# Transformer block: gated windowed and dilated attention, learned merge, output projection

A Trainium2 kernel in Tile, and a series of changes to it. Each change is traced through the code, then its result is given.

The kernel normalises x in `x_tile`, transposes it into fp16 high and low halves `XH` and `XL`, and runs fourteen attention units of sixteen steps each. A step projects 128 tokens on TensorE, normalises q and k, and runs the blocks whose keys are complete: scores, exponentials on ScalarE, transposed probabilities and the value product. Most weight loads and gate projections, and the maxima for later phases, are placed between steps through the `at` table. Finished outputs are gated and kept in DRAM, then split into `YH` and `YL`, merged with sigmoid gates, and projected into `out`. Semaphores and slot releases come from the tracked reads and writes of tiles, and the tiles of one tag are first written in code order.

## The inputs

The reference program's inputs, by name, type and shape:

~~~text
x: float32 [1, 2048, 1024]
norm_gain: float32 [1, 1024]
w_in: float32 [1, 1024, 8448]
q_norm_a: float32 [1, 64]
k_norm_a: float32 [1, 64]
q_norm_b: float32 [1, 64]
k_norm_b: float32 [1, 64]
sink_a: float32 [1, 8]
rel_bias: float32 [32, 32]
w_branch_a: float32 [1, 512, 1024]
w_branch_b: float32 [1, 512, 1024]
b_merge: float32 [1, 2, 1024]
w_out: float32 [1, 1024, 1024]
~~~

## The kernel

This version passes the check below.

~~~python
from contextlib import ExitStack
import numpy as np
import concourse.bass as bass
import concourse.bass_isa as bass_isa
import concourse.tile as tile
from concourse import mybir
from concourse.masks import make_identity
F32 = mybir.dt.float32
F16 = mybir.dt.float16
I32 = mybir.dt.int32
AF = mybir.ActivationFunctionType
OP = mybir.AluOpType
AX = mybir.AxisListType
PSUM = bass.MemoryType.PSUM
DRAM = bass.MemoryType.DRAM
S = 2048
D = 1024
NT = S // 128
NCH = D // 128
HD = 64
EPS = 1e-6
DIL = (1, 4, 16)
QKE = 2.0 ** -22
PSC = 2.0 ** 14
VSC = 2.0 ** -20
def unit_order():
    us = [("A", 0, 0)]
    for p in range(4):
        us.append(("B", p, 1))
        if p == 0:
            us.append(("A", 1, 0))
        us.append(("B", p, 2))
        us.append(("B", p, 0))
    return us
UNITS = unit_order()
NU = len(UNITS)
N_BIAS_A = 384
N_BIAS_B = 256
def block_kernel(tc, x, w_units, w_gate, w_mrg, w_out, gain, qkg, sink, bias_a, bias_b, b_merge, out):
    nc = tc.nc
    V = nc.vector
    A = nc.scalar
    G = nc.gpsimd
    T = nc.tensor
    es = ExitStack()
    cst = es.enter_context(tc.tile_pool(name="cst", bufs=1))
    xs = ExitStack()
    xp = xs.enter_context(tc.tile_pool(name="xp", bufs=1, side="right"))
    wp = es.enter_context(tc.tile_pool(name="wp", bufs=2))
    sm = es.enter_context(tc.tile_pool(name="sm", bufs=4))
    us = es.enter_context(tc.tile_pool(name="us", bufs=1))
    ubuf = us.tile([128, 192], F32, name="ubuf")
    ucount = [0]
    def ucol():
        ucount[0] += 1
        return ubuf[:, ucount[0] - 1:ucount[0]]
    dr = es.enter_context(tc.tile_pool(name="dr", bufs=1, space=DRAM))
    idf = cst.tile([128, 128], F32, name="idf")
    make_identity(nc, idf[:])
    idh = cst.tile([128, 128], F16, name="idh")
    V.tensor_copy(idh[:], idf[:])
    XH = xp.tile([128, NCH, S], F16, name="XH")
    XL = xp.tile([128, NCH, S], F16, name="XL")
    def pow2(mx, name):
        m = sm.tile([128, 1], F32, name="pw_m")
        V.tensor_scalar(m[:], mx, 2.0 ** -14, None, OP.max)
        p = sm.tile([128, 1], F32, name="pw_p")
        V.tensor_scalar(p[:].bitcast(I32), m[:].bitcast(I32), 0x7F800000, None, OP.bitwise_and)
        r = sm.tile([128, 1], F32, name="pw_r")
        V.reciprocal(r[:], p[:])
        s = ucol()
        inv = ucol()
        V.tensor_scalar(s[:], r[:], 2.0 ** 14, None, OP.mult)
        V.tensor_scalar(inv[:], p[:], 2.0 ** -14, None, OP.mult)
        return s, inv
    def allmax(mx):
        r = sm.tile([128, 1], F32, name="am")
        G.partition_all_reduce(r[:], mx, 128, bass_isa.ReduceOp.max)
        return r
    wtiles = {}
    def raw_tile():
        return wp.tile([128, NCH, 384], F32, name="wraw", bufs=1)
    def w_load(u):
        raw = raw_tile()
        src = w_units[u] if u < NU else w_mrg[u - NU]
        nc.sync.dma_start(out=raw[:], in_=src)
        wtiles[u] = [raw]
    def norm_scale(raw, junk, n, name):
        sq = sm.tile([128, 4], F32, name="wsq")
        for i in range(4):
            c = slice(2 * i, 2 * i + 2)
            A.activation(junk[:, c, :n], raw[:, c, :n], AF.Square, accum_out=sq[:, i:i + 1])
        m = sm.tile([128, 1], F32, name="wm1")
        V.tensor_reduce(m[:], sq[:], AX.X, OP.add)
        m = allmax(m[:])
        V.tensor_scalar(m[:], m[:], 2.0 ** -28, None, OP.max)
        p = sm.tile([128, 1], F32, name="pw_p")
        V.tensor_scalar(p[:].bitcast(I32), m[:].bitcast(I32), -0.5, float(0x5F3759DF), OP.mult, OP.add)
        V.tensor_scalar(p[:].bitcast(I32), p[:].bitcast(I32), 0x7F800000, None, OP.bitwise_and)
        s = ucol()
        inv = ucol()
        V.tensor_scalar(s[:], p[:], 2.0 ** 14, None, OP.mult)
        V.reciprocal(inv[:], s[:])
        return s, inv
    def w_scale(u):
        raw = wtiles[u][0]
        n = 384 if u < NU else 256
        wh = wp.tile([128, NCH, 384], F16, name="wh")
        wl = wp.tile([128, NCH, 384], F16, name="wl")
        s, inv = norm_scale(raw, wl, n, f"u{u}")
        wtiles[u] += [s, inv, wh, wl]
    def w_split(u, parts=(0, 1, 2, 3)):
        n = 384 if u < NU else 256
        raw, s, inv, wh, wl = wtiles[u]
        for i in parts:
            c = slice(2 * i, 2 * i + 2)
            A.activation(wh[:, c, :n], raw[:, c, :n], AF.Copy, scale=s[:])
            V.scalar_tensor_tensor(wl[:, c, :n], raw[:, c, :n], s[:], wh[:, c, :n], OP.mult, OP.subtract)
    main = ExitStack()
    qk = main.enter_context(tc.tile_pool(name="qk", bufs=3))
    gb = qk.tile([128, D], F32, name="qk")
    nc.sync.dma_start(out=gb[:], in_=gain.broadcast_to([128, D]))
    gmx = sm.tile([128, 1], F32, name="gmx")
    V.tensor_reduce(gmx[:], gb[:], AX.X, OP.max, apply_absolute_value=True)
    sx, ix = pow2(gmx[:], "x")
    V.tensor_scalar(sx[:], sx[:], 2.0 ** -5, None, OP.mult)
    V.tensor_scalar(ix[:], ix[:], 2.0 ** 5, None, OP.mult)
    V.tensor_scalar(gb[:], gb[:], sx[:], None, OP.mult)
    qg = cst.tile([128, 4, HD], F32, name="qg")
    nc.sync.dma_start(out=qg[:], in_=qkg.broadcast_to([128, 4, HD]))
    GT, ISIG, NSIG = [], [], []
    for b in range(2):
        g = cst.tile([128, HD], F32, name=f"g{b}")
        V.scalar_tensor_tensor(g[:], qg[:, 2 * b, :], -(HD ** -0.5), qg[:, 2 * b + 1, :], OP.mult, OP.mult)
        m = sm.tile([128, 1], F32, name="gm")
        V.tensor_reduce(m[:], g[:], AX.X, OP.max, apply_absolute_value=True)
        s, i = pow2(m[:], f"g{b}")
        V.tensor_scalar(g[:], g[:], s[:], 2.0 ** -14, OP.mult, OP.mult)
        isig = ucol()
        nsig = ucol()
        V.tensor_scalar(isig[:], i[:], 2.0 ** -8, None, OP.mult)
        V.tensor_scalar(nsig[:], s[:], -(2.0 ** 8), None, OP.mult)
        GT.append(g)
        ISIG.append(isig)
        NSIG.append(nsig)
    snk = cst.tile([128, 8], F32, name="snk")
    nc.sync.dma_start(out=snk[:], in_=sink.broadcast_to([128, 8]))
    nsnk = cst.tile([128, 8], F32, name="nsnk")
    V.tensor_scalar(nsnk[:], snk[:], -1.0, None, OP.mult)
    bmt = cst.tile([128, 16], F32, name="bmt")
    nc.sync.dma_start(out=bmt[:], in_=b_merge)
    def rsqrt(a, r, n, pool=False):
        y = sm.tile([128, 8], F32, name="rs_y")
        t = sm.tile([128, 8], F32, name="rs_t")
        yv, tv = y[:, :n], t[:, :n]
        V.tensor_scalar(yv.bitcast(I32), a.bitcast(I32), -0.5, float(0x5F3759DF), OP.mult, OP.add)
        for i in range(3):
            if pool:
                G.tensor_tensor(tv, yv, yv, OP.mult)
                G.tensor_tensor(tv, tv, a, OP.mult)
                G.tensor_scalar(tv, tv, -0.5, 1.5, OP.mult, OP.add)
                G.tensor_tensor(r if i == 2 else yv, tv, yv, OP.mult)
                continue
            V.tensor_tensor(tv, yv, yv, OP.mult)
            V.scalar_tensor_tensor(tv, tv, -0.5, a, OP.mult, OP.mult)
            V.scalar_tensor_tensor(r if i == 2 else yv, tv, 1.5, yv, OP.add, OP.mult)
    zd = [dr.tile([2, S, 132], F32, name=f"zd{p}") for p in range(4)]
    ytd = [dr.tile([128, S], F32, name=f"ytd{c}") for c in range(8)]
    gtd = [dr.tile([128, S], F32, name=f"gtd{c}") for c in range(8)]
    ymx = us.tile([128, 32], F32, name="ymx")
    wk = main.enter_context(tc.tile_pool(name="wk", bufs=2))
    bp = main.enter_context(tc.tile_pool(name="bp", bufs=2))
    pj_p = main.enter_context(tc.tile_pool(name="pj", bufs=2, space=PSUM))
    qt_p = main.enter_context(tc.tile_pool(name="qt", bufs=1, space=PSUM))
    s_p = main.enter_context(tc.tile_pool(name="sp", bufs=2, space=PSUM))
    pt_p = main.enter_context(tc.tile_pool(name="pt", bufs=2, space=PSUM))
    pv_p = main.enter_context(tc.tile_pool(name="pv", bufs=1, space=PSUM))
    def x_tile(t):
        xt = wk.tile([128, D], F32, name="zz")
        nc.sync.dma_start(out=xt[:], in_=x[128 * t:128 * t + 128, :])
        jk = wk.tile([128, D], F16, name="ya")
        ss = sm.tile([128, 1], F32, name="xss")
        A.activation(jk[:], xt[:], AF.Square, accum_out=ss[:])
        a = sm.tile([128, 1], F32, name="xa")
        V.tensor_scalar(a[:], ss[:], 1.0 / D, EPS, OP.mult, OP.add)
        r = sm.tile([128, 1], F32, name="xr")
        rsqrt(a[:], r[:], 1)
        G.tensor_scalar(xt[:], xt[:], r[:], None, OP.mult)
        G.tensor_tensor(xt[:], xt[:], gb[:], OP.mult)
        for h in range(2):
            ps = pt_p.tile([128, 4, 128], F32, name="pt")
            for c in range(4):
                cc = 4 * h + c
                T.transpose(ps[:, c, :], xt[:, 128 * cc:128 * cc + 128], idf[:])
            hi = XH[:, 4 * h:4 * h + 4, 128 * t:128 * t + 128]
            A.activation(hi, ps[:], AF.Copy)
            V.tensor_tensor(XL[:, 4 * h:4 * h + 4, 128 * t:128 * t + 128], ps[:], hi, OP.subtract)
    def xview(X, g, r, c, aligned):
        d = DIL[g]
        v = X[:].rearrange("p c (j d) -> p c d j", d=d)[:, :, r, :]
        if aligned:
            return v[:, :, 128 * c:128 * c + 128]
        if c == 0:
            L = S // d
            w = wk.tile([128, NCH, 128], F16, name="xw", bufs=2)
            G.tensor_copy(w[:, :, 0:64], v[:, :, L - 64:L])
            G.tensor_copy(w[:, :, 64:128], v[:, :, 0:64])
            return w
        return v[:, :, 128 * c - 64:128 * c + 64]
    class Unit:
        pass
    def unit_begin(u):
        un = Unit()
        un.kind, un.idx, un.g = UNITS[u]
        un.u = u
        s, inv, wh, wl = wtiles[u][1:5]
        un.wh, un.wl = wh, wl
        sig = sm.tile([128, 1], F32, name="sig")
        V.tensor_tensor(sig[:], s[:], sx[:], OP.mult)
        un.eps = ucol()
        V.tensor_tensor(un.eps[:], sig[:], sig[:], OP.mult)
        V.tensor_scalar(un.eps[:], un.eps[:], EPS * QKE, None, OP.mult)
        un.wsc = ucol()
        V.tensor_tensor(un.wsc[:], inv[:], ix[:], OP.mult)
        V.tensor_scalar(un.wsc[:], un.wsc[:], 2.0 ** 6, None, OP.mult)
        if un.kind == "A":
            un.nq, un.nk, un.nv = 4, 1, 1
            un.bias = bp.tile([128, 4, N_BIAS_A], F32, name="ba", bufs=1)
            nc.sync.dma_start(out=un.bias[:], in_=bias_a[un.idx])
            V.tensor_scalar(un.bias[:], un.bias[:], NSIG[0][:], None, OP.mult)
            un.L = S
        else:
            un.nq, un.nk, un.nv = 2, 2, 2
            un.bias = bp.tile([128, 2, N_BIAS_B], F32, name="bb")
            nc.sync.dma_start(out=un.bias[:], in_=bias_b[un.idx, un.g])
            V.tensor_scalar(un.bias[:], un.bias[:], NSIG[1][:], None, OP.mult)
            un.L = S // DIL[un.g]
        un.br = 0 if un.kind == "A" else 1
        un.v = {}
        return un
    def proj(un, r, c, aligned):
        ps = pj_p.tile([128, 384], F32, name="pj")
        i = 0
        xh = xview(XH, un.g, r, c, aligned)
        xl = xview(XL, un.g, r, c, aligned)
        for ch in range(NCH):
            for lhs, rhs in ((xh, un.wh), (xh, un.wl), (xl, un.wh)):
                T.matmul(ps[:], lhsT=lhs[:, ch, :], rhs=rhs[:, ch, :], start=(i == 0), stop=(i == 23))
                i += 1
        return ps
    def norm(un, ps, r, c, aligned):
        nq, nk, nv = un.nq, un.nk, un.nv
        nh = nq + nk
        w = nh * HD
        psq = ps[:, :w].rearrange("p (h e) -> p h e", e=HD)
        psv = ps[:, w:w + nv * HD].rearrange("p (h e) -> p h e", e=HD)
        rw = wk.tile([128, 5, HD], F32, name="rw", bufs=4)
        A.activation(rw[:, :nh, :], psq, AF.Copy)
        if aligned or c or un.kind == "A":
            vt = wk.tile([128, 2, 128], F16, name="vt", bufs=8)
        else:
            vt = wk.tile([128, 2, 128], F16, name="vw")
        A.activation(vt[:, :nv, 0:HD], psv, AF.Copy, scale=VSC)
        V.scalar_tensor_tensor(vt[:, :nv, HD:128], psv, VSC, vt[:, :nv, 0:HD], OP.mult, OP.subtract)
        sq = wk.tile([128, 5, HD], F32, name="qn")
        A.activation(sq[:, :nh, :], rw[:, :nh, :], AF.Square)
        ss = sm.tile([128, 8], F32, name="qss")
        V.tensor_reduce(ss[:, :nh], sq[:, :nh, :], AX.X, OP.add)
        V.tensor_scalar(ss[:, :nh], ss[:, :nh], QKE / HD, un.eps[:], OP.mult, OP.add)
        rr = sm.tile([128, 8], F32, name="qr")
        rsqrt(ss[:, :nh], rr[:, :nh], nh, pool=True)
        qn = rw
        V.tensor_tensor(qn[:, :nh, :], rw[:, :nh, :], rr[:, :nh].unsqueeze(2).to_broadcast([128, nh, HD]), OP.mult)
        G.tensor_tensor(qn[:, :nq, :], qn[:, :nq, :],
                        GT[un.br][:].unsqueeze(1).to_broadcast([128, nq, HD]), OP.mult)
        sp = wk.tile([128, 5, 3 * HD], F16, name="spl")
        A.activation(sp[:, :nh, 0:HD], qn[:, :nh, :], AF.Copy)
        V.tensor_tensor(sp[:, :nh, HD:2 * HD], qn[:, :nh, :], sp[:, :nh, 0:HD], OP.subtract)
        G.tensor_copy(sp[:, nq:nh, 2 * HD:], sp[:, nq:nh, 0:HD])
        pt = qt_p.tile([128, 6, 128], F16, name="qt")
        for h in range(nq):
            T.transpose(pt[:, h, :], sp[:, h, 0:128], idh[:])
        for h in range(nk):
            T.transpose(pt[:, nq + h, :], sp[:, nq + h, 0:128], idh[:])
            T.transpose(pt[:, nq + nk + h, :], sp[:, nq + h, HD:HD + 128], idh[:])
        un.v[(r, c)] = vt
        ns = nq + 2 * nk
        for h0, h1, dst, c0, n in un.place(r, c):
            A.activation(dst, pt[:, h0:h1, c0:c0 + n], AF.Copy)
    class Segments:
        def __init__(self, un):
            self.un = un
            self.A = un.kind == "A"
            self.kw = 768 if self.A else 640
            self.k0 = 128 if self.A else 64
            self.t = {}
            self.wrap = None
        def seg(self, r, s):
            if (r, s) not in self.t:
                un = self.un
                t = qk.tile([128, 3584], F16, name="qk")
                nq, nk = un.nq, 2 * un.nk
                q = t[:, :512 * nq].rearrange("p (h w) -> p h w", h=nq)
                k = t[:, 512 * nq:512 * nq + self.kw * nk].rearrange("p (h w) -> p h w", h=nk)
                self.t[(r, s)] = (q, k)
                if self.wrap is not None and s == 3:
                    G.tensor_copy(q[:, :, 448:512], self.wrap[:, 0:2, :])
                    G.tensor_copy(k[:, :, 512:576], self.wrap[:, 2:6, :])
            return self.t[(r, s)]
        def place(self, r, c):
            un = self.un
            nq, ns = un.nq, un.nq + 2 * un.nk
            L = un.L
            if self.A:
                pieces = [(128 * c, 0, 128)]
            elif c == 0:
                pieces = [(0, 64, 64)]
                if L > 512:
                    self.wrap = wk.tile([128, 6, 64], F16, name="wrap")
                    yield 0, 6, self.wrap[:], 0, 64
                else:
                    pieces.append((L - 64, 0, 64))
            else:
                pieces = [(128 * c - 64, 0, 128)]
            for pos, c0, n in pieces:
                for p0 in range(pos, pos + n, 64):
                    if p0 > pos and p0 // 512 == (p0 - 64) // 512:
                        continue
                    w = min(pos + n, (p0 // 512 + 1) * 512) - p0
                    q, _ = self.seg(r, p0 // 512)
                    o = p0 % 512
                    yield 0, nq, q[:, :, o:o + w], c0 + p0 - pos, w
                for s in range(-(-L // 512)):
                    a, b = max(pos, 512 * s - self.k0), min(pos + n, 512 * s + 512 + self.k0)
                    if a < b:
                        _, k = self.seg(r, s)
                        o = a - (512 * s - self.k0)
                        yield nq, ns, k[:, :, o:o + b - a], c0 + a - pos, b - a
        def qk(self, r, i, w0, w1):
            q, k = self.t[(r, i // 4)]
            o = 512 * (i // 4) - self.k0
            q0 = 128 * (i % 4)
            return (lambda h: q[:, h, q0:q0 + 128]), (lambda h: k[:, h, w0 - o:w1 - o])
    class Single:
        def __init__(self, un):
            self.t = {}
        def place(self, r, c):
            self.t[r] = qk.tile([128, 6, 128], F16, name="qk2")
            yield 0, 6, self.t[r][:], 0, 128
        def qk(self, r, i, w0, w1):
            t = self.t[r]
            return (lambda h: t[:, h, :]), (lambda h: t[:, 2 + h, w0:w1])
    def softmax_block(un, heads, r, i, w0, w1, b0, p0, width, kslot, stat):
        W = w1 - w0
        qa, ka = un.place_obj.qk(r, i, w0, w1)
        nh = len(heads)
        sps = s_p.tile([128, 512], F32, name="s")
        sv = sps[:, :nh * W].rearrange("p (h w) -> p h w", h=nh)
        for j, h in enumerate(heads):
            ks = kslot(h)
            for v in range(2):
                T.matmul(sv[:, j, :], lhsT=qa(h), rhs=ka(ks[v]),
                         start=(v == 0), stop=(v == 1))
        pr = wk.tile([128, 512], F32, name="pr", bufs=3)
        pv = pr[:, :nh * width].rearrange("p (h w) -> p h w", h=nh)
        if W < width:
            z0 = 0 if p0 else W
            G.memset(pv[:, :, z0:z0 + width - W], 0.0)
        for j, h in enumerate(heads):
            nm, den = stat(h)
            V.tensor_tensor_reduce(out=pv[:, j, p0:p0 + W], in0=sv[:, j, :], in1=un.bias[:, h, b0:b0 + W],
                                   scale=ISIG[un.br][:], scalar=3.0e38, op0=OP.add, op1=OP.min, accum_out=nm)
            A.activation(pv[:, j, p0:p0 + W], pv[:, j, p0:p0 + W], AF.Exp, bias=nm, scale=-1.0, accum_out=den)
        return pv
    def p_transpose(pv, nh, segs):
        ns = len(segs)
        pt = pt_p.tile([128, 4, 128], F32, name="pt")
        for h in range(nh):
            for s in range(ns):
                T.transpose(pt[:, h * ns + s, :], pv[:, h, 128 * s:128 * s + 128], idf[:])
        n = nh * ns
        ph = wk.tile([128, 4, 128], F16, name="ph")
        pl = wk.tile([128, 4, 128], F16, name="pl")
        A.activation(ph[:, :n, :], pt[:, :n, :], AF.Copy, scale=PSC)
        V.scalar_tensor_tensor(pl[:, :n, :], pt[:, :n, :], PSC, ph[:, :n, :], OP.mult, OP.subtract)
        return ph, pl
    def pv_mm(out, ph, pl, i0, segs, vh):
        n = 2 * len(segs)
        k = 0
        for s, vt in enumerate(segs):
            for p in (ph, pl):
                T.matmul(out, lhsT=p[:, i0 + s, :], rhs=vt[:, vh, :], start=(k == 0), stop=(k == n - 1))
                k += 1
    def evac_z(po, nh, zo):
        zl = wk.tile([128, 4, HD], F32, name="zl")
        A.activation(zl[:, :nh, :], po[:, :nh, HD:128], AF.Copy)
        V.tensor_tensor(zo, po[:, :nh, 0:HD], zl[:, :nh, :], OP.add)
    gw = {}
    def g_prep(c):
        raw = raw_tile()
        nc.sync.dma_start(out=raw[:, :, :128], in_=w_gate[c])
        gh = wk.tile([128, NCH, 128], F16, name="gh")
        gl = wk.tile([128, NCH, 128], F16, name="gl")
        s, inv = norm_scale(raw, gl, 128, f"gw{c}")
        A.activation(gh[:], raw[:, :, :128], AF.Copy, scale=s[:])
        V.scalar_tensor_tensor(gl[:], raw[:, :, :128], s[:], gh[:], OP.mult, OP.subtract)
        ih = ucol()
        V.tensor_scalar(ih[:], inv[:], ix[:], 0.5, OP.mult, OP.mult)
        gw[c] = (gh, gl, ih)
    def g_step(c, q):
        gh, gl, ih = gw[c]
        ps = pj_p.tile([128, 512], F32, name="pj")
        tproj(ps, gh, gl, 0, q)
        th = wk.tile([128, 512], F32, name="yo", bufs=3)
        A.activation(th[:], ps[:], AF.Tanh, scale=ih[:])
        V.scalar_tensor_tensor(th[:], th[:], 1.0, ps[:], OP.add, OP.mult)
        G.tensor_scalar(th[:], th[:], ih[:], None, OP.mult)
        nc.sync.dma_start(out=gtd[c][:, 512 * q:512 * q + 512], in_=th[:])
    def tproj(ps, wh, wl, c0, q, nch=NCH, XHt=XH, XLt=XL, ch0=0):
        i = 0
        n = 3 * nch
        ts = slice(512 * q, 512 * q + 512)
        for ch in range(ch0, ch0 + nch):
            for w, xx in ((wh, XHt), (wh, XLt), (wl, XHt)):
                T.matmul(ps[:], lhsT=w[:, ch, c0:c0 + 128], rhs=xx[:, ch, ts], start=(i == 0), stop=(i == n - 1))
                i += 1
    def y_store(yt, chunk, q):
        ts = slice(512 * q, 512 * q + 512)
        o = wk.tile([128, 512], F32, name="yo", bufs=3)
        nc.sync.dma_start(out=o[:], in_=gtd[chunk][:, ts])
        ps = pt_p.tile([128, 4, 128], F32, name="pt")
        for b in range(4):
            T.transpose(ps[:, b, :], yt(b), idf[:])
        V.tensor_tensor(o[:], ps[:].rearrange("p a b -> p (a b)"), o[:], OP.mult)
        k = 4 * chunk + q
        V.tensor_reduce(ymx[:, k:k + 1], o[:], AX.X, OP.max, apply_absolute_value=True)
        nc.sync.dma_start(out=ytd[chunk][:, ts], in_=o[:])
    def b_block(un, r, i, zout, stat):
        L = un.L
        n = L // 128
        if n == 1:
            w0, w1, b0, p0 = 0, 128, 64, 0
            segs = [un.v[(r, 0)]]
        else:
            w0, w1 = max(0, 128 * i - 64), min(L, 128 * i + 192)
            b0 = p0 = w0 - (128 * i - 64)
            segs = [un.v[(r, i)], un.v[(r, (i + 1) % n)]]
        pv = softmax_block(un, (0, 1), r, i, w0, w1, b0, p0, 128 * len(segs), lambda h: (h, 2 + h), stat)
        ph, pl = p_transpose(pv, 2, segs)
        po = pv_p.tile([128, 4, 128], F32, name="pv")
        for h in range(2):
            pv_mm(po[:, h, :], ph, pl, h * len(segs), segs, h)
        evac_z(po, 2, zout)
    def a_block(un, i, za, b):
        w0, w1 = max(0, 128 * i - 128), min(S, 128 * i + 256)
        b0 = w0 - (128 * i - 128)
        segs = [un.v[(0, c)] for c in range(w0 // 128, w1 // 128)]
        po = pv_p.tile([128, 4, 128], F32, name="pv")
        for h in range(4):
            pv = softmax_block(un, (h,), 0, i, w0, w1, b0, 0, w1 - w0, lambda h: (0, 1),
                               lambda h: (za[:, b, 256 + h:257 + h], za[:, b, 260 + h:261 + h]))
            ph, pl = p_transpose(pv, 1, segs)
            pv_mm(po[:, h, :], ph, pl, 0, segs, 0)
        evac_z(po, 4, za[:, b, 0:256].rearrange("p (h e) -> p h e", e=HD))
    def a_merge(un, za, q):
        j = un.idx
        nm, den = za[:, :, 256:260], za[:, :, 260:264]
        sh = [128, 4, 4]
        n2 = sm.tile(sh, F32, name="am_n")
        V.tensor_tensor(n2[:], nm, nsnk[:, 4 * j:4 * j + 4].unsqueeze(1).to_broadcast(sh), OP.min)
        e1 = sm.tile(sh, F32, name="am_e1")
        V.tensor_tensor(e1[:], n2[:], nm, OP.subtract)
        e2 = sm.tile(sh, F32, name="am_e2")
        V.tensor_tensor(e2[:], n2[:], snk[:, 4 * j:4 * j + 4].unsqueeze(1).to_broadcast(sh), OP.add)
        A.activation(e1[:], e1[:], AF.Exp)
        A.activation(e2[:], e2[:], AF.Exp)
        sd = sm.tile(sh, F32, name="am_sd")
        V.tensor_tensor(sd[:], den, e1[:], OP.mult)
        V.tensor_tensor(sd[:], sd[:], e2[:], OP.add)
        V.reciprocal(sd[:], sd[:])
        V.scalar_tensor_tensor(e1[:], e1[:], un.wsc[:], sd[:], OP.mult, OP.mult)
        for b in range(4):
            zv = za[:, b, 0:256].rearrange("p (h e) -> p h e", e=HD)
            G.tensor_tensor(zv, zv, e1[:, b, :].unsqueeze(2).to_broadcast([128, 4, HD]), OP.mult)
        for c in range(2):
            y_store(lambda b: za[:, b, 128 * c:128 * c + 128], 2 * j + c, q)
    def b_merge_q(zz, y, wscs):
        nm = zz[:, :, :, 128:130]
        den = zz[:, :, :, 130:132]
        s1 = [128, 2, 2]
        mn = sm.tile(s1, F32, name="bm_n")
        V.tensor_tensor(mn[:], nm[:, 0], nm[:, 1], OP.min)
        V.tensor_tensor(mn[:], mn[:], nm[:, 2], OP.min)
        e = sm.tile([128, 3, 2, 2], F32, name="bm_e")
        V.tensor_tensor(e[:], mn[:].unsqueeze(1).to_broadcast([128, 3, 2, 2]), nm, OP.subtract)
        A.activation(e[:], e[:], AF.Exp)
        ed = sm.tile([128, 3, 2, 2], F32, name="bm_d")
        V.tensor_tensor(ed[:], e[:], den, OP.mult)
        sd = sm.tile(s1, F32, name="bm_s")
        V.tensor_tensor(sd[:], ed[:, 0], ed[:, 1], OP.add)
        V.tensor_tensor(sd[:], sd[:], ed[:, 2], OP.add)
        V.reciprocal(sd[:], sd[:])
        for g in range(3):
            V.scalar_tensor_tensor(e[:, g], e[:, g], wscs[g][:], sd[:], OP.mult, OP.mult)
            zv = zz[:, g, :, 0:128].rearrange("p b (h e) -> p b h e", e=HD)
            G.tensor_tensor(zv, zv, e[:, g].unsqueeze(3).to_broadcast([128, 2, 2, HD]), OP.mult)
        V.tensor_tensor(y, zz[:, 0, :, 0:128], zz[:, 1, :, 0:128], OP.add)
        V.tensor_tensor(y, y, zz[:, 2, :, 0:128], OP.add)
    pmx = {}
    def pre_pass(k):
        raw = raw_tile()
        if k < 3:
            n = min(3, 8 - 3 * k)
            for i in range(n):
                nc.sync.dma_start(out=raw[:, :, 128 * i:128 * i + 128], in_=w_mrg[3 * k + i, :, :, 256:384])
            for nm, c in (("a", slice(0, 4)), ("b", slice(4, 8))):
                pre_max(nm, raw[:, c, :128 * n], AX.XY)
        else:
            h, i = divmod(k - 3, 2)
            rv = raw[:].rearrange("p a b -> p (a b)")[:, :2048]
            nc.sync.dma_start(out=rv.rearrange("p (a b) -> p a b", b=512), in_=w_out[h, :, 4 * i:4 * i + 4, :])
            pre_max("o", rv, AX.X)
    def pre_max(nm, v, ax):
        m = sm.tile([128, 1], F32, name="pm2")
        V.tensor_reduce(m[:], v, ax, OP.max, apply_absolute_value=True)
        if nm in pmx:
            V.tensor_tensor(pmx[nm][:], pmx[nm][:], m[:], OP.max)
        else:
            pmx[nm] = ucol()
            V.tensor_copy(pmx[nm][:], m[:])
    def steps(un):
        kind, j, g = UNITS[un.u]
        if kind == "A":
            za = None
            for c in range(NT):
                norm(un, proj(un, 0, c, True), 0, c, True)
                for b in ready(c, NT):
                    if b % 4 == 0:
                        za = wk.tile([128, 4, 264], F32, name="zz")
                    a_block(un, b, za, b % 4)
                    if b % 4 == 3:
                        a_merge(un, za, b // 4)
                yield
        elif g == 0:
            zz = y = None
            for c in range(NT):
                norm(un, proj(un, 0, c, False), 0, c, False)
                for b in ready(c, NT):
                    q, bb = divmod(b, 2)
                    if bb == 0:
                        zz = wk.tile([128, 3, 2, 132], F32, name="zz")
                        for gg in range(2):
                            nc.sync.dma_start(
                                out=zz[:, 1 + gg],
                                in_=zd[j][gg, 256 * q:256 * q + 256, :].rearrange("(b p) f -> p b f", p=128))
                        if q % 2 == 0:
                            y = wk.tile([128, 4, 128], F32, name="ya")
                    b_block(un, 0, b, zz[:, 0, bb, 0:128].rearrange("p (h e) -> p h e", e=HD),
                            lambda h: (zz[:, 0, bb, 128 + h:129 + h], zz[:, 0, bb, 130 + h:131 + h]))
                    if bb == 1:
                        h = 2 * (q % 2)
                        b_merge_q(zz, y[:, h:h + 2, :], [wscs[("B", j, gg)] for gg in range(3)])
                        if h:
                            y_store(lambda i: y[:, i, :], 4 + j, q // 2)
                yield
        else:
            d = DIL[g]
            n = S // d // 128
            for r in range(d):
                for c in range(n):
                    norm(un, proj(un, r, c, n == 1), r, c, n == 1)
                    for b in ready(c, n):
                        z = wk.tile([128, 132], F32, name="z", bufs=3)
                        b_block(un, r, b, z[:, 0:128].rearrange("p (h e) -> p h e", e=HD),
                                lambda h: (z[:, 128 + h:129 + h], z[:, 130 + h:131 + h]))
                        dst = zd[j][g - 1].rearrange("(j d) f -> d j f", d=d)[r, 128 * b:128 * b + 128, :]
                        nc.sync.dma_start(out=dst, in_=z[:])
                    yield
    def ready(c, n):
        return ([c - 1] if c else []) + ([c] if c == n - 1 else [])
    wscs = {}
    at = {}
    def add(u, step, f, *args):
        at.setdefault((u, step), []).append((f, args))
    for u in range(NU):
        add(u, 1, w_load, u + 1)
        add(u, 3, w_scale, u + 1)
        for k in range(4):
            add(u, 4 + k, w_split, u + 1, (k,))
        if 3 <= u < 10:
            add(u, 13, pre_pass, u - 3)
    g_at = {2: (0, 8, [(0, 9), (0, 11), (0, 13), (0, 15)]), 3: (0, 8, [(1, 1), (1, 4), (1, 7), (1, 10)]),
            4: (1, 11, [(2, 1), (2, 3), (2, 5), (2, 7)]), 5: (1, 11, [(2, 9), (2, 11), (2, 13), (2, 15)])}
    for c, u in ((6, UNITS.index(("B", 1, 0))), (7, UNITS.index(("B", 2, 0)))):
        g_at[c] = (u - 1, 14, [(u, 2), (u, 5), (u, 8), (u, 11)])
    for c, (u, k, st) in g_at.items():
        add(u, k, g_prep, c)
        for q in range(4):
            add(st[q][0], st[q][1], g_step, c, q)
    g_prep(0)
    g_prep(1)
    w_load(0)
    for t in range(4):
        x_tile(t)
    w_scale(0)
    w_split(0)
    for u in range(NU):
        un = unit_begin(u)
        wscs[UNITS[u]] = un.wsc
        un.place_obj = (Single if un.kind == "B" and un.g == 2 else Segments)(un)
        un.place = un.place_obj.place
        gen = steps(un)
        for k in range(NT):
            if u == 0 and k % 2 == 0 and k < 8:
                q = k // 2
                g_step(0, q)
                g_step(1, q)
                if q < 3:
                    for t in range(4):
                        x_tile(4 * q + 4 + t)
            next(gen)
            for f, args in at.get((u, k), []):
                f(*args)
        next(gen, None)
    main.close()
    fin = ExitStack()
    yp = fin.enter_context(tc.tile_pool(name="yp", bufs=1, reuse_waits="tile"))
    ps_p = fin.enter_context(tc.tile_pool(name="fps", bufs=8, space=PSUM, reuse_waits="tile"))
    wo_p = fin.enter_context(tc.tile_pool(name="wo", bufs=1, reuse_waits="tile"))
    YH = yp.tile([128, 8, S], F16, name="YH")
    YL = yp.tile([128, 8, S], F16, name="YL")
    sa, ia = pow2(allmax(pmx["a"][:])[:], "wa")
    sb, ib = pow2(allmax(pmx["b"][:])[:], "wb")
    so, io = pow2(allmax(pmx["o"][:])[:], "wo")
    ys, yi = {}, {}
    def y_split(f1, c):
        m = sm.tile([128, 1], F32, name="ym")
        V.tensor_reduce(m[:], ymx[:, 4 * c:4 * c + 4], AX.X, OP.max)
        ys[c], yi[c] = pow2(allmax(m[:])[:], f"y{c}")
        for q in range(4):
            ts = slice(512 * q, 512 * q + 512)
            yg = f1.tile([128, 512], F32, name=f"fg{q % 2}")
            nc.sync.dma_start(out=yg[:], in_=ytd[c][:, ts])
            A.activation(YH[:, c, ts], yg[:], AF.Copy, scale=ys[c][:])
            V.scalar_tensor_tensor(YL[:, c, ts], yg[:], ys[c][:], YH[:, c, ts], OP.mult, OP.subtract)
    f2s = ExitStack()
    f2 = f2s.enter_context(tc.tile_pool(name="f2", bufs=2, reuse_waits="tile"))
    for c in range(8):
        y_split(f2, c)
    rho, invb = {}, []
    bnd = ucol()
    for k, (s, inv) in enumerate(((sa, ia), (sb, ib))):
        mi = ucol()
        V.tensor_tensor(mi[:], yi[4 * k][:], yi[4 * k + 1][:], OP.max)
        V.tensor_tensor(mi[:], mi[:], yi[4 * k + 2][:], OP.max)
        V.tensor_tensor(mi[:], mi[:], yi[4 * k + 3][:], OP.max)
        rm = ucol()
        V.reciprocal(rm[:], mi[:])
        V.tensor_tensor(rm[:], rm[:], s[:], OP.mult)
        for c in range(4 * k, 4 * k + 4):
            rho[c] = ucol()
            V.tensor_tensor(rho[c][:], rm[:], yi[c][:], OP.mult)
        iv = ucol()
        V.tensor_tensor(iv[:], mi[:], inv[:], OP.mult)
        invb.append(iv)
    V.tensor_tensor(bnd[:], invb[0][:], invb[1][:], OP.add)
    V.tensor_scalar(bnd[:], bnd[:], 2.0 ** 39, None, OP.mult)
    s_m, i_m = pow2(bnd[:], "m")
    for k in range(2):
        V.tensor_tensor(invb[k][:], invb[k][:], s_m[:], OP.mult)
    i_o = ucol()
    V.tensor_tensor(i_o[:], i_m[:], io[:], OP.mult)
    def br_split(u):
        raw, wh, wl = wtiles[u][0], wtiles[u][3], wtiles[u][4]
        for c in range(8):
            A.activation(wh[:, c, 256:384], raw[:, c, 256:384], AF.Copy, scale=rho[c][:])
            V.scalar_tensor_tensor(wl[:, c, 256:384], raw[:, c, 256:384], rho[c][:], wh[:, c, 256:384],
                                   OP.mult, OP.subtract)
    mtd = dr.tile([8, 128, 2, S], F16, name="mtd")
    woh = {}
    def wo_prep(h):
        woh[h] = (wo_p.tile([128, NCH, 512], F16, name="woh"), wo_p.tile([128, NCH, 512], F16, name="wol"))
        for i in range(2):
            raw = raw_tile()
            rv = raw[:].rearrange("p a b -> p (a b)")[:, :2048].rearrange("p (a b) -> p a b", b=512)
            nc.sync.dma_start(out=rv, in_=w_out[h, :, 4 * i:4 * i + 4, :])
            for k in range(4):
                o = woh[h][0][:, 4 * i + k, :]
                A.activation(o, rv[:, k, :], AF.Copy, scale=so[:])
                V.scalar_tensor_tensor(woh[h][1][:, 4 * i + k, :], rv[:, k, :], so[:], o, OP.mult, OP.subtract)
    br_split(NU)
    for dc in range(8):
        u = NU + dc
        s, inv, wh, wl = wtiles[u][1:5]
        im = ucol()
        V.tensor_tensor(im[:], inv[:], ix[:], OP.mult)
        for q in range(4):
            if dc < 7:
                if q == 0:
                    w_load(u + 1)
                elif q == 1:
                    w_scale(u + 1)
                elif q == 2:
                    w_split(u + 1)
                else:
                    br_split(u + 1)
            elif q == 0:
                wo_prep(0)
            ts = slice(512 * q, 512 * q + 512)
            gs = []
            for k in range(2):
                ps = ps_p.tile([128, 512], F32, name="fps")
                tproj(ps, wh, wl, 128 * k, q)
                g = f2.tile([128, 512], F32, name=f"fg{k}")
                A.activation(g[:], ps[:], AF.Sigmoid, bias=bmt[:, 8 * k + dc:8 * k + dc + 1], scale=im[:])
                gs.append(g)
            for k in range(2):
                ps = ps_p.tile([128, 512], F32, name="fps")
                tproj(ps, wh, wl, 256, q, 4, YH, YL, 4 * k)
                V.scalar_tensor_tensor(gs[k][:], ps[:], invb[k][:], gs[k][:], OP.mult, OP.mult)
            V.tensor_tensor(gs[0][:], gs[0][:], gs[1][:], OP.add)
            mm = f2.tile([128, 2, 512], F16, name="mm")
            A.activation(mm[:, 0, :], gs[0][:], AF.Copy)
            V.tensor_tensor(mm[:, 1, :], gs[0][:], mm[:, 0, :], OP.subtract)
            nc.sync.dma_start(out=mtd[dc, :, :, ts], in_=mm[:])
    f2s.close()
    xs.close()
    with tc.tile_pool(name="f3", bufs=3, side="right", reuse_waits="tile") as f3:
        MQ = []
        for h in range(2):
            if h == 1:
                wo_prep(1)
            for t in range(NT):
                q, tt = divmod(t, 4)
                if h == 0 and tt == 0:
                    m = f3.tile([128, 8, 2, 512], F16, name="mq", bufs=4)
                    for k in range(2):
                        nc.sync.dma_start(out=m[:, :, k, :],
                                          in_=mtd[:, :, k, 512 * q:512 * q + 512].rearrange("c p t -> p c t"))
                    MQ.append(m)
                m = MQ[q]
                xr = f3.tile([128, 512], F32, name="xr")
                nc.sync.dma_start(out=xr[:], in_=x[128 * t:128 * t + 128, 512 * h:512 * h + 512])
                ps = ps_p.tile([128, 512], F32, name="fps")
                i = 0
                for ch in range(8):
                    for k, w in ((0, 0), (0, 1), (1, 0)):
                        T.matmul(ps[:], lhsT=m[:, ch, k, 128 * tt:128 * tt + 128], rhs=woh[h][w][:, ch, :],
                                 start=(i == 0), stop=(i == 23))
                        i += 1
                V.scalar_tensor_tensor(xr[:], ps[:], i_o[:], xr[:], OP.mult, OP.add)
                nc.sync.dma_start(out=out[128 * t:128 * t + 128, 512 * h:512 * h + 512], in_=xr[:])
    fin.close()
    es.close()
def _t5_bucket(rel):
    half, exact = 16, 8
    n = np.abs(rel)
    nf = np.maximum(n, exact).astype(np.float64)
    large = exact + (np.log(nf / exact) / np.log(1024 / exact) * (half - exact)).astype(np.int64)
    large = np.minimum(large, half - 1)
    return (rel > 0).astype(np.int64) * half + np.where(n < exact, n, large)
def _bias_index(width, half, stride):
    q = np.arange(128)[:, None]
    rel = np.arange(width)[None, :] - (width - 128) // 2 - q
    return np.where(np.abs(rel) <= half, _t5_bucket(rel * stride), 32)
def _unit_cols(kind, j, g):
    if kind == "A":
        return np.concatenate([np.arange(256 * j, 256 * j + 256), np.arange(512 + 64 * j, 576 + 64 * j),
                               np.arange(640 + 64 * j, 704 + 64 * j)])
    o = 512 * g + 128 * j
    return np.concatenate([np.arange(b + o, b + o + 128) for b in (768, 2304, 3840)])
def _rows(w):
    return w.reshape(-1, 128, w.shape[1]).transpose(1, 0, 2)
def _layout(x, norm_gain, w_in, q_norm_a, k_norm_a, q_norm_b, k_norm_b, sink_a, rel_bias,
            w_branch_a, w_branch_b, b_merge, w_out):
    w = w_in[0]
    w_units = np.stack([_rows(w[:, _unit_cols(*u)]) for u in UNITS])
    w_gate = np.stack([_rows(w[:, 5376 + 128 * c:5504 + 128 * c]) for c in range(8)])
    wb = np.concatenate([w_branch_a[0], w_branch_b[0]], axis=0)
    w_mrg = np.stack([
        _rows(np.concatenate([w[:, 6400 + 128 * c:6528 + 128 * c], w[:, 7424 + 128 * c:7552 + 128 * c],
                              wb[:, 128 * c:128 * c + 128]], axis=1)) for c in range(8)])
    wo = np.stack([_rows(w_out[0][:, 512 * h:512 * h + 512]) for h in range(2)])
    tab = np.concatenate([rel_bias, np.full((1, rel_bias.shape[1]), -1e30, np.float32)], axis=0)
    ba = tab[_bias_index(N_BIAS_A, 128, 1)][:, :, :8]
    bias_a = ba.transpose(2, 0, 1).reshape(2, 4, 128, N_BIAS_A).transpose(0, 2, 1, 3)
    bias_b = np.stack([tab[_bias_index(N_BIAS_B, 64, DIL[g])][:, :, 8 + 8 * g:16 + 8 * g]
                       .transpose(2, 0, 1).reshape(4, 2, 128, N_BIAS_B).transpose(0, 2, 1, 3)
                       for g in range(3)], axis=1)
    qkg = np.stack([q_norm_a[0], k_norm_a[0], q_norm_b[0], k_norm_b[0]])[None]
    bm = b_merge[0].reshape(2, 8, 128).transpose(2, 0, 1).reshape(128, 16)
    return [x[0], w_units, w_gate, w_mrg, wo, norm_gain, qkg, sink_a, bias_a, bias_b, bm]
_INS = ["x", "w_units", "w_gate", "w_mrg", "w_out", "gain", "qkg", "sink", "bias_a", "bias_b", "b_merge"]
def kernel(**inputs):
    import concourse.bacc as _bacc
    from concourse.bass_utils import run_bass_kernel_spmd as _run
    nc = _bacc.Bacc("TRN2", target_bir_lowering=False, num_devices=1)
    arrays, args = {}, []
    for name, a in zip(_INS, _layout(**{k: np.asarray(v) for k, v in inputs.items()})):
        a = np.ascontiguousarray(a)
        arrays[f"in_{name}_dram"] = a
        args.append(nc.dram_tensor(f"in_{name}_dram", a.shape, mybir.dt.from_np(a.dtype), kind="ExternalInput").ap())
    args.append(nc.dram_tensor("out_0_dram", (S, D), F32, kind="ExternalOutput").ap())
    with tile.TileContext(nc, schedule_with_timeline_sim=True) as tc:
        block_kernel(tc, *args)
    r = _run(nc, [arrays], core_ids=[0])
    return r.results[0]["out_0_dram"].reshape(1, S, D)
~~~

## The check

Each version is built for the chip and then run in the instruction-level simulator with its race detector on. The run must end, and the outputs must be finite and agree with the reference within bounds. A version can fail by a data race (a PSUM bank conflict among them), a semaphore race, a deadlock, NaN or inf, wrong values, a read of memory that it has not written, or a refusal by the build. The simulator fills memory that was never written with NaN and refuses most reads of bytes that still belong to an earlier tile. Tile gives a tile its slot at its first write; tiles of one tag take their slots in the order in which the code first writes them, while other ready work may be reordered; a deadlock over slots is found when the kernel is built.

## Change 1, to the kernel above

~~~diff
--- before.py
+++ after.py
@@ -176,7 +176,7 @@
     pt_p = main.enter_context(tc.tile_pool(name="pt", bufs=2, space=PSUM))
     pv_p = main.enter_context(tc.tile_pool(name="pv", bufs=1, space=PSUM))
     def x_tile(t):
-        xt = wk.tile([128, D], F32, name="zz")
+        xt = wk.tile([128, D], F32, name="zz") if t % 2 else qk.tile([128, D], F32, name="qk")
         nc.sync.dma_start(out=xt[:], in_=x[128 * t:128 * t + 128, :])
         jk = wk.tile([128, D], F16, name="ya")
         ss = sm.tile([128, 1], F32, name="xss")
@@ -185,8 +185,7 @@
         V.tensor_scalar(a[:], ss[:], 1.0 / D, EPS, OP.mult, OP.add)
         r = sm.tile([128, 1], F32, name="xr")
         rsqrt(a[:], r[:], 1)
-        G.tensor_scalar(xt[:], xt[:], r[:], None, OP.mult)
-        G.tensor_tensor(xt[:], xt[:], gb[:], OP.mult)
+        V.scalar_tensor_tensor(xt[:], xt[:], r[:], gb[:], OP.mult, OP.mult)
         for h in range(2):
             ps = pt_p.tile([128, 4, 128], F32, name="pt")
             for c in range(4):
@@ -589,7 +588,7 @@
             add(u, 4 + k, w_split, u + 1, (k,))
         if 3 <= u < 10:
             add(u, 13, pre_pass, u - 3)
-    g_at = {2: (0, 8, [(0, 9), (0, 11), (0, 13), (0, 15)]), 3: (0, 8, [(1, 1), (1, 4), (1, 7), (1, 10)]),
+    g_at = {2: (0, 0, [(0, 2), (0, 4), (0, 6), (0, 8)]), 3: (0, 8, [(0, 10), (0, 12), (0, 14), (1, 1)]),
             4: (1, 11, [(2, 1), (2, 3), (2, 5), (2, 7)]), 5: (1, 11, [(2, 9), (2, 11), (2, 13), (2, 15)])}
     for c, u in ((6, UNITS.index(("B", 1, 0))), (7, UNITS.index(("B", 2, 0)))):
         g_at[c] = (u - 1, 14, [(u, 2), (u, 5), (u, 8), (u, 11)])
@@ -597,13 +596,19 @@
         add(u, k, g_prep, c)
         for q in range(4):
             add(st[q][0], st[q][1], g_step, c, q)
-    g_prep(0)
-    g_prep(1)
-    w_load(0)
-    for t in range(4):
-        x_tile(t)
-    w_scale(0)
-    w_split(0)
+    for q in range(4):
+        for t in range(4 * q, 4 * q + 4):
+            x_tile(t)
+        if q == 0:
+            g_prep(0)
+            g_prep(1)
+            w_load(0)
+        g_step(0, q)
+        g_step(1, q)
+        if q == 1:
+            w_scale(0)
+        if q == 2:
+            w_split(0)
     for u in range(NU):
         un = unit_begin(u)
         wscs[UNITS[u]] = un.wsc
@@ -611,13 +616,6 @@
         un.place = un.place_obj.place
         gen = steps(un)
         for k in range(NT):
-            if u == 0 and k % 2 == 0 and k < 8:
-                q = k // 2
-                g_step(0, q)
-                g_step(1, q)
-                if q < 3:
-                    for t in range(4):
-                        x_tile(4 * q + 4 + t)
             next(gen)
             for f, args in at.get((u, k), []):
                 f(*args)
@@ -639,7 +637,7 @@
         ys[c], yi[c] = pow2(allmax(m[:])[:], f"y{c}")
         for q in range(4):
             ts = slice(512 * q, 512 * q + 512)
-            yg = f1.tile([128, 512], F32, name=f"fg{q % 2}")
+            yg = f1.tile([128, 512], F32, name="yg", bufs=4)
             nc.sync.dma_start(out=yg[:], in_=ytd[c][:, ts])
             A.activation(YH[:, c, ts], yg[:], AF.Copy, scale=ys[c][:])
             V.scalar_tensor_tensor(YL[:, c, ts], yg[:], ys[c][:], YH[:, c, ts], OP.mult, OP.subtract)
~~~

All sixteen x_tile calls and gates 0 and 1 now come before the unit loop, with x inputs alternating between zz and qk, one fused vector scaling, earlier gates 2 and 3, and a four-slot yg tag. Two things are to be checked: whether gb, the even x inputs and the first unit's segments can share the three qk slots, and whether f2 with yg fits in SBUF beside the pools still open.

`gb` is the first tile of tag `qk` (`bufs=3`), and the eight even `x_tile` calls follow it. An x tile is free once its eight transposes have read it, and those need only the two `pt` slots, which the `XH` copy and the `XL` subtraction release. `gb` has its last reader in the sixteenth `x_tile`, before `unit_begin(0)`. `gb` and two x tiles therefore fill the slots, and segments follow later in code; unit 0 keeps at most two segments live. `g_step(0, 3)` and `g_step(1, 3)` also precede the loop, so `g_prep(2)` at step 0 waits only on earlier work for `gh`, `gl` and `wraw`.

At `f2`, `main.close()` has returned `qk`, `wk` and `bp`. Still open are `XH`/`XL` 64 KiB, `YH`/`YL` 64, `wp` 36, `wo` 16, and `cst`, `sm` and `us` together about 7.3: about 187.3 KiB. The Trainium skill (SBUF — State Buffer) gives about 208 usable. `f2` asks for `yg` 8, `fg0` 4, `fg1` 4 and `mm` 4, so 20 KiB fits in the roughly 20.7 left.

Verdict: it passes the check.

Result: the version passed the check.

## Change 2, to the kernel above

~~~diff
--- before.py
+++ after.py
@@ -176,7 +176,7 @@
     pt_p = main.enter_context(tc.tile_pool(name="pt", bufs=2, space=PSUM))
     pv_p = main.enter_context(tc.tile_pool(name="pv", bufs=1, space=PSUM))
     def x_tile(t):
-        xt = wk.tile([128, D], F32, name="zz")
+        xt = wk.tile([128, D], F32, name="zz") if t % 2 else qk.tile([128, D], F32, name="qk")
         nc.sync.dma_start(out=xt[:], in_=x[128 * t:128 * t + 128, :])
         jk = wk.tile([128, D], F16, name="ya")
         ss = sm.tile([128, 1], F32, name="xss")
~~~

Even-numbered x_tile calls now take their input tile from the qk tag instead of zz, while the calls stay interleaved with the first unit's steps. Two things are to be checked: whether every even x_tile can get a qk slot while gb and the segments of Segments.seg are live, and whether the pt tiles of x_tile can be written in code order ahead of those p_transpose needs to release a segment.

Tag `qk` has three slots. `gb` keeps one until `x_tile(15)` at k = 4. Segment (0, 0) is first written at c = 0, and (0, 1) at c = 3, because its keys begin at 512 − 128 = 384. Segment (0, 0) still receives keys 512 to 639 from `norm` at c = 4 and is read by block 3, which `ready(4, 16)` yields there. `x_tile(12)` at k = 4 comes after (0, 1) and before c = 4, so it finds all three slots taken.

Without its DMA, `x_tile(12)` cannot write its `rs_y`. `norm` at c = 4 takes the same `rs_y` tag later in code, so it cannot write its own; block 3 never scores, (0, 0) is never freed, and `gb` still waits for `x_tile(12)`. The circle is closed.

The `pt` tiles of `x_tile(12)` also precede block 3's. `x_tile(13)` sits in one `zz` slot behind them, `za` holds the other until `a_merge`, and `x_tile(15)` gets none. `g_step(0, 3)` lacks its columns, so gates 0 and 1 keep both `gl` slots. The build deadlocks.

Verdict: it deadlocks.

Result: the version deadlocked.

~~~text
DeadlockException: Deadlock detected!
Tile ba_5639 (needed by I-5640, InstDMACopy from kernel.py::229) is waiting for a slot of tag 'ba' (without tag= or offset=, a tile's tag is its name) of pool 'bp' (bufs=1); all of that tag's slots are held by ba_401.
Tile bb_9987 (needed by I-9988, InstDMACopy from kernel.py::235) is waiting for a slot of tag 'bb' (without tag= or offset=, a tile's tag is its name) of pool 'bp' (bufs=2); all of that tag's slots are held by bb_3811, bb_8453.
Tile wraw_2462 (needed by I-2463, InstDMACopy from kernel.py::401) is waiting for a slot of tag 'wraw' (without tag= or offset=, a tile's tag is its name) of pool 'wp' (bufs=1); all of that tag's slots are held by wraw_2440.
[cut]
~~~

## Change 3, to the kernel above

~~~diff
--- before.py
+++ after.py
@@ -583,20 +583,21 @@
     def add(u, step, f, *args):
         at.setdefault((u, step), []).append((f, args))
     for u in range(NU):
-        add(u, 1, w_load, u + 1)
-        add(u, 3, w_scale, u + 1)
+        add(u, 3, w_load, u + 1)
+        add(u, 6, w_scale, u + 1)
         for k in range(4):
-            add(u, 4 + k, w_split, u + 1, (k,))
+            add(u, 8 + k, w_split, u + 1, (k,))
         if 3 <= u < 10:
             add(u, 13, pre_pass, u - 3)
-    g_at = {2: (0, 8, [(0, 9), (0, 11), (0, 13), (0, 15)]), 3: (0, 8, [(1, 1), (1, 4), (1, 7), (1, 10)]),
-            4: (1, 11, [(2, 1), (2, 3), (2, 5), (2, 7)]), 5: (1, 11, [(2, 9), (2, 11), (2, 13), (2, 15)])}
+    for k, (c, u) in enumerate(((2, 0), (3, 0), (4, 2), (5, 2))):
+        b = 8 * (k % 2)
+        add(u - 1 if u and not b else u, 13 if u and not b else (0, 5)[k % 2], g_prep, c)
+        for q in range(4):
+            add(u, b + 2 * q + 1, g_step, c, q)
     for c, u in ((6, UNITS.index(("B", 1, 0))), (7, UNITS.index(("B", 2, 0)))):
-        g_at[c] = (u - 1, 14, [(u, 2), (u, 5), (u, 8), (u, 11)])
-    for c, (u, k, st) in g_at.items():
-        add(u, k, g_prep, c)
+        add(u - 1, 14, g_prep, c)
         for q in range(4):
-            add(st[q][0], st[q][1], g_step, c, q)
+            add(u, 3 * q + 2, g_step, c, q)
     g_prep(0)
     g_prep(1)
     w_load(0)
@@ -611,8 +612,8 @@
         un.place = un.place_obj.place
         gen = steps(un)
         for k in range(NT):
-            if u == 0 and k % 2 == 0 and k < 8:
-                q = k // 2
+            if u == 0 and k % 4 == 0:
+                q = k // 4
                 g_step(0, q)
                 g_step(1, q)
                 if q < 3:
~~~

The change delays each unit's weight load, scale and split, reschedules gates 2 to 5, and spreads gates 0 and 1 and the later x_tile calls over every fourth step. Two things are to be checked: whether each g_prep gets its wraw, gh and gl slots without waiting on work ordered after it, and whether every g_step reads only XH and XL columns that an earlier x_tile has written.

`gh` and `gl` have two slots each, held by gates 0 and 1 until `g_step(0, 3)` and `g_step(1, 3)`, now at k = 12. `g_prep(2)` is placed at step 0 and `g_step(2, 0)` at step 1. The first matmul of `g_step(2, 0)` reads gate 2's `gh`, so its `pj` tile cannot be written. Every later `pj` tile waits behind it in code order: the projections from c = 2 on, and `g_step(0, 1)` at k = 4. Gate 2 therefore waits for gates 0 and 1, which wait behind gate 2's `pj`. Its raw tile keeps `wraw`, so `w_load(1)` waits; the blocks stop too, leaving `za` and `x_tile(8)` in the two `zz` slots.

`g_prep(3)` at step 5 holds another circle: its `wsq` precedes that of `w_scale(1)`, yet its raw tile needs `wraw` from `w_split(1)`. The first circle already stops `w_load(1)`.

`g_step(2, 3)` at step 7 reads columns 1536 to 2047, which `x_tile(12)` to `x_tile(15)` write at k = 8. That unwritten read belongs to simulation; the deadlock comes earlier, in the build.

Verdict: it deadlocks.

Result: the version deadlocked.

~~~text
DeadlockException: Deadlock detected!
Tile ba_5617 (needed by I-5618, InstDMACopy from kernel.py::229) is waiting for a slot of tag 'ba' (without tag= or offset=, a tile's tag is its name) of pool 'bp' (bufs=1); all of that tag's slots are held by ba_401.
Tile bb_9987 (needed by I-9988, InstDMACopy from kernel.py::235) is waiting for a slot of tag 'bb' (without tag= or offset=, a tile's tag is its name) of pool 'bp' (bufs=2); all of that tag's slots are held by bb_3931, bb_8453.
Tile wraw_1168 (needed by I-1169, InstDMACopy from kernel.py::86) is waiting for a slot of tag 'wraw' (without tag= or offset=, a tile's tag is its name) of pool 'wp' (bufs=1); all of that tag's slots are held by wraw_675.
[cut]
~~~

## Change 4, on top of change 1

~~~diff
--- before.py
+++ after.py
@@ -176,7 +176,7 @@
     pt_p = main.enter_context(tc.tile_pool(name="pt", bufs=2, space=PSUM))
     pv_p = main.enter_context(tc.tile_pool(name="pv", bufs=1, space=PSUM))
     def x_tile(t):
-        xt = wk.tile([128, D], F32, name="zz") if t % 2 else qk.tile([128, D], F32, name="qk")
+        xt = wk.tile([128, D], F32, name="zz")
         nc.sync.dma_start(out=xt[:], in_=x[128 * t:128 * t + 128, :])
         jk = wk.tile([128, D], F16, name="ya")
         ss = sm.tile([128, 1], F32, name="xss")
@@ -588,7 +588,7 @@
             add(u, 4 + k, w_split, u + 1, (k,))
         if 3 <= u < 10:
             add(u, 13, pre_pass, u - 3)
-    g_at = {2: (0, 0, [(0, 2), (0, 4), (0, 6), (0, 8)]), 3: (0, 8, [(0, 10), (0, 12), (0, 14), (1, 1)]),
+    g_at = {2: (0, 8, [(0, 9), (0, 11), (0, 13), (0, 15)]), 3: (0, 8, [(1, 1), (1, 4), (1, 7), (1, 10)]),
             4: (1, 11, [(2, 1), (2, 3), (2, 5), (2, 7)]), 5: (1, 11, [(2, 9), (2, 11), (2, 13), (2, 15)])}
     for c, u in ((6, UNITS.index(("B", 1, 0))), (7, UNITS.index(("B", 2, 0)))):
         g_at[c] = (u - 1, 14, [(u, 2), (u, 5), (u, 8), (u, 11)])
@@ -616,6 +616,13 @@
         un.place = un.place_obj.place
         gen = steps(un)
         for k in range(NT):
+            if u == 0 and k % 2 == 0 and k < 8:
+                q = k // 2
+                g_step(0, q)
+                g_step(1, q)
+                if q < 3:
+                    for t in range(4):
+                        x_tile(4 * q + 4 + t)
             next(gen)
             for f, args in at.get((u, k), []):
                 f(*args)
@@ -637,7 +644,7 @@
         ys[c], yi[c] = pow2(allmax(m[:])[:], f"y{c}")
         for q in range(4):
             ts = slice(512 * q, 512 * q + 512)
-            yg = f1.tile([128, 512], F32, name="yg", bufs=4)
+            yg = f1.tile([128, 512], F32, name=f"fg{q % 2}")
             nc.sync.dma_start(out=yg[:], in_=ytd[c][:, ts])
             A.activation(YH[:, c, ts], yg[:], AF.Copy, scale=ys[c][:])
             V.scalar_tensor_tensor(YL[:, c, ts], yg[:], ys[c][:], YH[:, c, ts], OP.mult, OP.subtract)
~~~

The change puts x inputs back in zz, restores the old gate schedule and fg tags, and adds x_tile and g_step calls inside the first unit while keeping those before the loop. Two things are to be checked: whether the repeated writes of XH, XL and gtd leave the same values, ordered against their readers, and whether gb, gh, gl and zz slots stay available for the second round without a circular wait.

The second round repeats `x_tile(4)` to `x_tile(15)` from the same `x` and the same scaled `gb`, which `x_tile` only reads, so `XH` and `XL` receive the same values. Tracked dependencies put each rewrite after the earlier `g_step` reads, and every later `proj` after the rewrite. `g_step(0, q)` and `g_step(1, q)` repeat with unchanged `gh`, `gl` and `ih` at k = 2q. `y_store` first reads `gtd` for piece q after block 4q + 3, at c = 4q + 4 or, for the last piece, c = 15, later in code.

In `zz`, the `za` tile of blocks 0 to 3 holds one slot from c = 1 until `a_merge` at c = 4; `x_tile(8)` to `x_tile(15)` pass through the other in turn. `qk` now serves only `gb` and segments: `gb`, (0, 0) and (0, 1) fill three slots, and (0, 2) is first written at c = 7, after `x_tile(15)` and block 3. Gates 0 and 1 release `gh` and `gl` after k = 6, before `g_prep(2)` and `g_prep(3)` at step 8. Each wait points to earlier code.

Verdict: it passes the check.

Result: the version passed the check.

## Change 5, on top of change 4

~~~diff
--- before.py
+++ after.py
@@ -176,7 +176,7 @@
     pt_p = main.enter_context(tc.tile_pool(name="pt", bufs=2, space=PSUM))
     pv_p = main.enter_context(tc.tile_pool(name="pv", bufs=1, space=PSUM))
     def x_tile(t):
-        xt = wk.tile([128, D], F32, name="zz")
+        xt = wk.tile([128, D], F32, name="zz") if t % 2 else qk.tile([128, D], F32, name="qk")
         nc.sync.dma_start(out=xt[:], in_=x[128 * t:128 * t + 128, :])
         jk = wk.tile([128, D], F16, name="ya")
         ss = sm.tile([128, 1], F32, name="xss")
@@ -588,7 +588,7 @@
             add(u, 4 + k, w_split, u + 1, (k,))
         if 3 <= u < 10:
             add(u, 13, pre_pass, u - 3)
-    g_at = {2: (0, 8, [(0, 9), (0, 11), (0, 13), (0, 15)]), 3: (0, 8, [(1, 1), (1, 4), (1, 7), (1, 10)]),
+    g_at = {2: (0, 0, [(0, 2), (0, 4), (0, 6), (0, 8)]), 3: (0, 8, [(0, 10), (0, 12), (0, 14), (1, 1)]),
             4: (1, 11, [(2, 1), (2, 3), (2, 5), (2, 7)]), 5: (1, 11, [(2, 9), (2, 11), (2, 13), (2, 15)])}
     for c, u in ((6, UNITS.index(("B", 1, 0))), (7, UNITS.index(("B", 2, 0)))):
         g_at[c] = (u - 1, 14, [(u, 2), (u, 5), (u, 8), (u, 11)])
@@ -616,8 +616,8 @@
         un.place = un.place_obj.place
         gen = steps(un)
         for k in range(NT):
-            if u == 0 and k % 2 == 0 and k < 8:
-                q = k // 2
+            if u == 0 and k % 4 == 0:
+                q = k // 4
                 g_step(0, q)
                 g_step(1, q)
                 if q < 3:
~~~

The change alternates x inputs between zz and qk, moves gates 2 and 3 earlier, and spaces the in-loop g_step and x_tile calls four steps apart. Two things are to be checked: whether g_prep(2) can get gh and gl slots before its first g_step while gates 0 and 1 still have steps to come, and whether the in-loop even x_tile calls can get qk slots beside gb and the live segments.

The two slots each of `gh` and `gl` belong to gates 0 and 1, which are read again inside unit 0 at k = 0, 4, 8 and 12. `g_prep(2)` stands at step 0, so the Square in `norm_scale` that would write its `gl` waits for k = 12. `g_step(2, 0)` stands at step 2 and its matmul needs gate 2's `gh`, so its `pj` tile stays unwritten. The `pj` tiles of c = 3 and of `g_step(0, 1)` at k = 4 come later in that tag's order and cannot pass it. Gates 0 and 1 never reach their last steps, their slots are never freed, and the circle is closed. Gate 2's raw tile keeps `wraw` from `w_load(1)`; `za` and `x_tile(9)` keep `zz` from `x_tile(11)`.

`x_tile(8)` at k = 4 holds a second fault: `gb`, segment (0, 0) and segment (0, 1) fill the three `qk` slots, and (0, 0) needs c = 4, whose `rs_y` follows that of `x_tile(8)`. The first circle stops c = 3, where (0, 1) is first written, so it is met first. The build deadlocks.

Verdict: it deadlocks.

Result: the version deadlocked.

~~~text
DeadlockException: Deadlock detected!
Tile ba_6283 (needed by I-6284, InstDMACopy from kernel.py::228) is waiting for a slot of tag 'ba' (without tag= or offset=, a tile's tag is its name) of pool 'bp' (bufs=1); all of that tag's slots are held by ba_1057.
Tile bb_10631 (needed by I-10632, InstDMACopy from kernel.py::234) is waiting for a slot of tag 'bb' (without tag= or offset=, a tile's tag is its name) of pool 'bp' (bufs=2); all of that tag's slots are held by bb_4545, bb_9097.
Tile wraw_1488 (needed by I-1489, InstDMACopy from kernel.py::86) is waiting for a slot of tag 'wraw' (without tag= or offset=, a tile's tag is its name) of pool 'wp' (bufs=1); all of that tag's slots are held by wraw_1327.
[cut]
~~~

## Change 6, to the kernel above

~~~diff
--- before.py
+++ after.py
@@ -399,8 +399,8 @@
     def g_prep(c):
         raw = raw_tile()
         nc.sync.dma_start(out=raw[:, :, :128], in_=w_gate[c])
-        gh = wk.tile([128, NCH, 128], F16, name="gh")
-        gl = wk.tile([128, NCH, 128], F16, name="gl")
+        gh = wp.tile([128, NCH, 128], F16, name="gh")
+        gl = wp.tile([128, NCH, 128], F16, name="gl")
         s, inv = norm_scale(raw, gl, 128, f"gw{c}")
         A.activation(gh[:], raw[:, :, :128], AF.Copy, scale=s[:])
         V.scalar_tensor_tensor(gl[:], raw[:, :, :128], s[:], gh[:], OP.mult, OP.subtract)
@@ -611,8 +611,8 @@
         un.place = un.place_obj.place
         gen = steps(un)
         for k in range(NT):
-            if u == 0 and k % 2 == 0 and k < 8:
-                q = k // 2
+            if u == 0 and k % 4 == 0:
+                q = k // 4
                 g_step(0, q)
                 g_step(1, q)
                 if q < 3:
@@ -639,7 +639,7 @@
         ys[c], yi[c] = pow2(allmax(m[:])[:], f"y{c}")
         for q in range(4):
             ts = slice(512 * q, 512 * q + 512)
-            yg = f1.tile([128, 512], F32, name=f"fg{q % 2}")
+            yg = f1.tile([128, 512], F32, name="yg", bufs=4)
             nc.sync.dma_start(out=yg[:], in_=ytd[c][:, ts])
             A.activation(YH[:, c, ts], yg[:], AF.Copy, scale=ys[c][:])
             V.scalar_tensor_tensor(YL[:, c, ts], yg[:], ys[c][:], YH[:, c, ts], OP.mult, OP.subtract)
~~~

The change moves gh and gl from wk to wp, spaces the first unit's g_step and x_tile calls four steps apart, and gives y_split a four-slot yg tag. Two things are to be checked: whether wp's added tiles and yg fit in SBUF with YH, YL, XH, XL and the wo pool, and whether g_prep(2) and g_prep(3) can get gh and gl slots before gates 0 and 1 finish.

One `gh` or `gl` tile is 8 × 128 × 2 bytes, 2 KiB per partition, and `wp` has `bufs=2`, so the move adds 8 KiB to a pool that stays open to the end. While `main` is open this is neutral, since `wk` loses the same 8. At `f2`, `wk` is gone but `wp` is not: `wp` 44 KiB, `XH`/`XL` 64, `YH`/`YL` 64, `wo` 16, and `cst`, `sm` and `us` about 7.3 make about 195.3 KiB. The Trainium skill (SBUF — State Buffer) gives about 208 usable, so less than 13 KiB is left. `f2` asks for `yg` 4 × 2, `fg0` 2 × 2, `fg1` 2 × 2 and `mm` 2 × 2, which is 20 KiB. The pool cannot be placed.

`g_step(0, 3)` and `g_step(1, 3)` now run at k = 12, while `g_prep(2)` is at step 8 and `g_step(2, 0)` at step 9. Gate 2 needs a slot of gates 0 and 1, whose last `pj` tiles follow its own: a deadlock. Scheduling starts only after `block_kernel` has returned, so the refusal of `f2` comes first.

Verdict: the build refuses it.

Result: the version was refused by the build.

~~~text
ValueError: Not enough space for pool "f2" with 20 kb per partition, max_allocated=0 in MemoryType.SB. There was 12.59375 kb per partition left
  Pool allocated at kernel.py:647
  line 805, in kernel: block_kernel(tc, *args)
  line 754, in block_kernel: es.close()
~~~
